# A change to a kernel

A Trainium2 kernel in raw Bass. Each change is traced through the code before it is run; then its result is given, and at the end why.

## The inputs

From the reference program:

~~~python
D_MODEL = 4096
BATCH = 1
SEQ = 256
DEPTH = 1
D_MIX = D_MODEL
MLSTM_WIDTH = D_MIX // 2
MLSTM_HEADS = 4
MLSTM_V_DIM = MLSTM_WIDTH // MLSTM_HEADS
MLSTM_QK_DIM = MLSTM_V_DIM // 2
MLSTM_QK_WIDTH = MLSTM_HEADS * MLSTM_QK_DIM
MLSTM_CHUNK = 64
CONV_WIDTH = 4
NSA_WIDTH = D_MIX - MLSTM_WIDTH
NSA_HEAD_DIM = 128
NSA_HEADS = NSA_WIDTH // NSA_HEAD_DIM
NSA_KV_GROUPS = 4
NSA_HPG = NSA_HEADS // NSA_KV_GROUPS
NSA_KV_WIDTH = NSA_KV_GROUPS * NSA_HEAD_DIM
CMP_BLOCK = 32
CMP_STRIDE = 16
SLC_BLOCK = 64
SLC_TOP_N = 16
WINDOW = 512
QUERY_BLOCK = 64
FORCE_BONUS = 1000.0
REL_BUCKETS = 32
REL_MAX_EXACT = REL_BUCKETS // 2
REL_MAX_DISTANCE = 1024
RMS_EPS = 1e-6
NEG_LOGIT = -1e30
SPLIT_SIZES = (
    MLSTM_QK_WIDTH, MLSTM_QK_WIDTH, MLSTM_WIDTH, MLSTM_WIDTH, MLSTM_WIDTH,
    MLSTM_HEADS, MLSTM_HEADS,
    NSA_WIDTH,
    NSA_KV_WIDTH, NSA_KV_WIDTH,
    NSA_KV_WIDTH, NSA_KV_WIDTH,
    NSA_KV_WIDTH, NSA_KV_WIDTH,
    3 * NSA_HEADS,
    NSA_WIDTH,
)
def setup_inputs(seed: int = 0) -> dict:
    key = jax.random.key(seed)
    ks = jax.random.split(key, 16)
    nrm = jax.random.normal
    f32 = jnp.float32
    return {
        "x": nrm(ks[0], (BATCH, SEQ, D_MODEL), f32),
        "norm_gain": 1.0 + 0.02 * nrm(ks[1], (D_MODEL,), f32),
        "w_in": nrm(ks[2], (D_MODEL, IN_COLS), f32) * D_MODEL ** -0.5,
        "w_conv": nrm(ks[3], (CONV_WIDTH, 2 * MLSTM_QK_WIDTH), f32) * CONV_WIDTH ** -0.5,
        "b_igate": 0.1 * nrm(ks[4], (MLSTM_HEADS,), f32),
        "b_fgate": 3.0 + 0.5 * nrm(ks[5], (MLSTM_HEADS,), f32),
        "mlstm_norm_gain": 1.0 + 0.02 * nrm(ks[6], (MLSTM_WIDTH,), f32),
        "cmp_k_pos": 0.1 * nrm(ks[7], (CMP_BLOCK, NSA_HEAD_DIM), f32),
        "cmp_k_w1": nrm(ks[8], (CMP_BLOCK, NSA_HEAD_DIM, NSA_HEAD_DIM), f32) * (CMP_BLOCK * NSA_HEAD_DIM) ** -0.5,
        "cmp_k_w2": nrm(ks[9], (NSA_HEAD_DIM, NSA_HEAD_DIM), f32) * NSA_HEAD_DIM ** -0.5,
        "cmp_v_pos": 0.1 * nrm(ks[10], (CMP_BLOCK, NSA_HEAD_DIM), f32),
        "cmp_v_w1": nrm(ks[11], (CMP_BLOCK, NSA_HEAD_DIM, NSA_HEAD_DIM), f32) * (CMP_BLOCK * NSA_HEAD_DIM) ** -0.5,
        "cmp_v_w2": nrm(ks[12], (NSA_HEAD_DIM, NSA_HEAD_DIM), f32) * NSA_HEAD_DIM ** -0.5,
        "rel_bias": 0.5 * nrm(ks[13], (REL_BUCKETS, NSA_HEADS), f32),
        "w_out": nrm(ks[14], (D_MIX, D_MODEL), f32) * D_MIX ** -0.5,
        "final_norm_gain": 1.0 + 0.02 * nrm(ks[15], (D_MODEL,), f32),
    }
def setup_inputs(seed=0):
    import zlib
    import numpy as np
    out = dict(_drawn_inputs(seed))
    spreads = {}
    factors = {'norm_gain': 3.787,
     'b_igate': 8.0,
     'mlstm_norm_gain': 7.184,
     'cmp_k_pos': 8.0,
     'cmp_k_w1': 2.716,
     'cmp_k_w2': 2.771,
     'cmp_v_pos': 5.289,
     'final_norm_gain': 2.826}
    for name, (base, spread) in spreads.items():
        noise = np.random.default_rng([zlib.crc32(name.encode()), seed]).standard_normal(out[name].shape)
        drawn = base * np.exp(spread * noise) if base else spread * noise
        out[name] = jnp.asarray(drawn.astype(out[name].dtype))
    for name, factor in factors.items():
        out[name] = (out[name] * factor).astype(out[name].dtype)
    return out
~~~

## The kernel

This version passes the check below. Parts that the changes do not touch are left out, as marked.

~~~python
import math
from contextlib import ExitStack
import numpy as np
import concourse.bass as bass
from concourse import mybir
F32 = mybir.dt.float32
F32R = mybir.dt.float32r
ALU = mybir.AluOpType
ACT = mybir.ActivationFunctionType
AX = mybir.AxisListType.X
P = 128
T = 256
TT = T // P
D = 4096
KT_IN = D // P
BW = 512
PAIRS = KT_IN // 2
RING = 4
LOADED = 32
LOOKAHEAD = 3
# ... lines 21 to 37 left out
SMALL_PAIRS, CMP_PAIRS = 4, 4
EXTRA = SMALL_PAIRS + 2 * CMP_PAIRS
SMALL_K = KT_IN // SMALL_PAIRS
CMP_PL = CMP_S // CMP_PAIRS
MIXED = 2
def mixed_block():
    steps, extras = [], list(range(EXTRA))
    for c in range(PAIRS):
        if c % 2 == 1 or c >= 2 * SMALL_PAIRS:
            steps.append((extras.pop(0), None))
        steps.append((None, c))
    assert not extras
    return [(MIXED * PAIRS + j, *step) for j, step in enumerate(steps)]
UNIT0, UNIT_STEP, UNITS = 3, 3, HPG * TT
TOE = 383
NP16 = 16
CHUNKS = T // CMP_S
CIN = GROUPS * T + CMP_L
# ... lines 56 to 62 stand in the diff
class Count:
    def __init__(self):
        self.base, self.n, self.i, self.per = 0, 0, None, 0
    def enter(self, i, per):
        self.base, self.n, self.i, self.per = self.base + self.n, 0, i, per
    def leave(self, turns):
        assert self.n == self.per, (self.n, self.per)
        self.base, self.n, self.i = self.base + self.per * turns, 0, None
    def value(self):
        v = self.base + self.n
# ... lines 73 to 79 stand in the diff
        def sb(name, cols, dt=F32, parts=P):
            return ctx.enter_context(nc.sbuf_tensor(name, [parts, cols], dt))
        def sem(name):
            return ctx.enter_context(nc.semaphore(name))
# ... lines 84 to 91 stand in the diff
        w_raw = sb("w_raw", RING * 2 * BW)
        w_split = sb("w_split", 2 * RING * 2 * BW, F32R)[:, :].rearrange("p (s c) -> p s c", s=2)
        w_hi, w_lo = w_split[:, 0], w_split[:, 1]
        KIB = 1024
        arena_start = (nc.sbuf_base + 31) // 32 * 32
        sb("arena", (32 * KIB + 55552) // 4)
        def at(name, kib, cols, dt=F32, parts=P):
            return nc.alloc_sbuf_tensor_at(name, [parts, cols], dt,
                                           offset=arena_start + int(kib * KIB))
        wide = at("wide", 0, TT * D)
        x_nat = wide[:, :].rearrange("p (a d) -> p a d", a=TT)
        mix_a = wide[:, 0:D].rearrange("p (a c) -> p a c", a=TT)
        mix_m = wide[:, D:2 * D].rearrange("p (a c) -> p a c", a=TT)
        res = x_nat
        cin = [[at(f"cmp_{kind}_{part}", (2 * i + j) * 5.5, CIN, F32R)[:, :]
                for j, part in enumerate(("hi", "lo"))] for i, kind in enumerate("kv")]
        def by_group(m):
            return m[:, 0:GROUPS * T].rearrange("p (g t) -> p g t", t=T)
        k_hi, k_lo = [at(n, 16 + 8 * i, 2 * GROUPS * T, F32R)[:, :].rearrange(
            "p (j g t) -> p j g t", j=2, g=GROUPS) for i, n in enumerate(("k_hi", "k_lo"))]
        Z = 32
# ... lines 113 to 143 left out
        sw_hi, sw_lo = [at(n, Z + 51.25 + 1.5 * i, 384, F32R) for i, n in enumerate(("sw_hi", "sw_lo"))]
        gain_f = at("gain_f", Z + 16, D)
        xres = at("xres", Z + 32, 2 * TT * BW)[:, :].rearrange("p (n a c) -> p n a c", n=2, a=TT)
        junk = at("junk", Z + 36, 1024)
        warm = at("warm", Z + 46, BW, F32R)
        hid_n = at("hid_n", Z + 43, 2 * 2 * P, parts=ROWS)
        hid = at("hid", Z + 40, 2 * 64)
        hid_e = at("hid_e", Z + 40.5, 2 * 64)
        a_row = at("a_row", Z + 41, T, parts=4)
        m_row = at("m_row", Z + 42, T, parts=4)
        c128 = sb("c128", consts.shape[1])
        const = {}
        o = 0
        for name, n in CONST_COLS:
            const[name] = c128[:, o:o + n]
            o += n
        ident, tri, diag_mask = const["ident"], const["tri"], const["diag_mask"]
        cmp_01 = const["cmp_01"].rearrange("p (a n) -> p a n", a=TT)
# ... lines 162 to 168 stand in the diff
        ss = sb("ss", TT)
        rstd = sb("rstd", TT)
        m_half = sb("m_half", TT)
        eps_m = sb("eps_m", TT)
        inv_m = sb("inv_m", TT)
        def by_head(name, n=HEADS_M):
            return sb(name, TT * n)[:, :].rearrange("p (a n) -> p a n", a=TT)
        small = by_head("small", N_SMALL)
        g_sig = by_head("g_sig", N_GATE)
        f_abs, log_f, f_cum = by_head("f_abs"), by_head("log_f"), by_head("f_cum")
        a_col, e_neg_m = by_head("a_col"), by_head("e_neg_m")
        m_neg = sb("m_neg", TT * HEADS_M)[:, :].rearrange("p (h a) -> p h a", a=TT)
        hid_b = sb("hid_b", 2)
        kc_split = sb("kc_split", 2 * GROUPS * NP16, F32R)[:, :].rearrange("p (s c) -> p s c", s=2)
        kc_hi, kc_lo = kc_split[:, 0], kc_split[:, 1]
        nmax = sb("nmax", 3)
        rsum = sb("rsum", 3)
        coef = sb("coef", 3)
        den = sb("den", TT)
        ssm = sb("ssm", TT)
        hr = sb("hr", TT)
        ssf = by_head("ssf", N_OUT)
        fr = sb("fr", TT)
        spare = sb("spare", 3)
        acc = [[bank("acc_a0"), bank("acc_a1")], [bank("acc_b0"), bank("acc_b1")]]
        bx, by, bz, bv = bank("bank_x"), bank("bank_y"), bank("bank_z"), bank("bank_v")
        def halves(t):
# ... lines 196 to 202 stand in the diff
        warm_set = sem("warm_set")
        consts_in = sem("consts_in")
        w_loaded = [sem(f"w_loaded{i}") for i in range(RING)]
        hi_done = sem("hi_done")
        lo_done = sem("lo_done")
        pe_used = sem("pe_used")
        acc0_full = sem("acc0_full")
        acc0_free = sem("acc0_free")
        acc1_free = sem("acc1_free")
        act_chain = sem("act_chain")
        dve_chain = sem("dve_chain")
        pool_chain = sem("pool_chain")
        pre_pe, pre_dve, pre_act, pre_pool = [sem(f"pre_{e}") for e in ("pe", "dve", "act", "pool")]
        ht_ready = sem("ht_ready")
        ht_hi = sem("ht_hi")
        ht_lo = sem("ht_lo")
        toe_in = sem("toe_in")
        tr_done = sem("tr_done")
# ... lines 221 to 278 left out
        XC = 512
        T_CK, T_CV, T_SK, T_WK, T_AQ, T_MQK = 0, 1, 2, 3, 4, 8
        def piece_map(*entries):
            found = {}
            for slot, piece in entries:
                found.setdefault(slot, []).append(piece)
            return found
        @block.sync
        def _(sp):
            def slot_of(s, k=0, n=2):
                return w_raw[:, (2 * s + k) * BW:(2 * s + k + n) * BW]
            def fetch(q, s, cols=2 * BW):
                if not isinstance(q, int) or q >= RING:
                    sp.wait_ge(lo_done, q - RING + 1)
                sp.dma_start(slot_of(s)[:, 0:cols], w_all[bass.ds(q * P, P), 0:cols]
                             ).then_inc(w_loaded[s], LOADED)
            def fetch_x(i):
                sp.dma_start(x_nat[:, :, i * XC:(i + 1) * XC],
# ... lines 297 to 305 stand in the diff
            fetch_xt(0)
            sp.dma_start(slot_of(0, 0, 1), w_all[0:P, 0:BW]).then_inc(half_in, 16)
            sp.dma_start(slot_of(0, 1, 1), w_all[0:P, BW:2 * BW]
                         ).then_inc(w_loaded[0], LOADED)
# ... lines 310 to 323 stand in the diff
            for q in range(PAIRS, 2 * PAIRS):
                fetch(q, q % RING)
            for q, i, _ in mixed_block():
                fetch(q, q % RING, SMALL_K * N_SMALL if i is not None and i < SMALL_PAIRS else 2 * BW)
            with sp.Fori(MIXED + 1, B_OUT + N_OUT) as b:
                for c in range(PAIRS):
                    fetch(b * PAIRS + (c + EXTRA), c % RING)
            y_dram = out[0].rearrange("(a p) d -> p a d", p=P)
            for t, done in enumerate((y0_done, y1_done)):
                for i in range(4):
                    cols = slice(i * Y_COLS, (i + 1) * Y_COLS)
                    sp.wait_ge(done, i + 1)
                    if (t, i) == (0, 3):
                        sp.wait_ge(y0_last, 1)
                    sp.dma_start(y_dram[:, t, cols], res[:, t, cols]).then_inc(stored, 16)
            sp.wait_ge(stored, 2 * 4 * 16)
        @block.tensor
        def _(pe):
# ... lines 342 to 349 left out
            def wide(parity, t, kk, s, k):
                cols = slice((2 * s + k) * BW, (2 * s + k + 1) * BW)
                toks = slice(t * P, (t + 1) * P)
                return passes(acc[parity][t][:, :], (lhs_hi[:, kk, toks], lhs_lo[:, kk, toks]),
                              (w_hi[:, cols], w_lo[:, cols]), kk == 0, kk == KT_IN - 1)
            def pair(b, c, parity, free=None):
                s = c % RING
                pe.wait_ge(lo_done, b * PAIRS + (c + extra + 1))
# ... lines 358 to 364 left out
                last.then_inc(pe_used, 1)
            def stream(b, parity, pieces=None):
                free = None
                if not isinstance(b, int) or b >= 2:
                    free = ((acc0_free, b - 1), (acc1_free, b - 1))
                for c in range(PAIRS):
                    for piece in (pieces or {}).get(c, ()):
                        piece()
                    pair(b, c, parity, free)
            def transpose_stage(event, b):
                pe.wait_ge(acc0_free, b + 1)
                pe.wait_ge(acc1_free, b + 1)
                if not isinstance(event, int) or event > 0:
                    pe.wait_ge(tr_lo, event)
                for cc in range(4):
                    for t in range(TT):
                        o = (cc % 2) * T + t * P
                        last = pe.transpose((bv, bx)[cc // 2][:, o:o + P],
                                            stage[:, t, cc * P:(cc + 1) * P], ident)
                last.then_inc(tr_done, 1)
# ... lines 385 to 414 stand in the diff
            stream(1, 1, {6: [lambda: transpose_stage(T_CK, 0)]})
            def small_pair(q, i):
                for t in range(TT):
                    for k in range(SMALL_K):
                        kk = i * SMALL_K + k
                        col = (q % RING) * 2 * BW + k * N_SMALL
                        toks = slice(t * P, (t + 1) * P)
                        yield two_products((by, bz)[t][:, :], N_SMALL,
                                           (lhs_hi[:, kk, toks], lhs_lo[:, kk, toks]),
                                           w_split[:, :, col:col + N_SMALL],
                                           kk == 0, kk == KT_IN - 1)
            def compressor_pair(q, j, i):
                for m in range(CMP_PL):
                    at_ = i * CMP_PL + m
                    cols = slice((q % RING) * 2 * BW, (q % RING + 1) * 2 * BW)
                    yield passes((bx, bv)[j][0:ROWS, 0:2 * P].rearrange("p (h e) -> p h e", h=2),
                                 [part[:, at_:at_ + (ROWS - 1) * CMP_S + 1:CMP_S]
                                  for part in cin[j]],
                                 [w[:, cols].rearrange("p (h c) -> p h c", h=2)[
                                     :, :, m * P:(m + 1) * P] for w in (w_hi, w_lo)],
                                 at_ == 0, at_ == CMP_S - 1)
            def narrow_products(q, i):
# ... lines 437 to 439 left out
                pe.wait_ge(lo_done, q + 1)
# ... lines 441 to 443 left out
            for n, (q, i, c) in enumerate(steps):
# ... lines 445 to 455 left out
                pe.wait_ge(lo_done, q + 1)
                for t in range(TT):
                    if c == 0:
                        pe.wait_ge((acc0_free, acc1_free)[t], MIXED - 1)
                    for k in range(2):
                        for _ in range(share):
                            last = next(narrow)
                        if closes and (t, k) == (TT - 1, 1):
                            last.then_inc(pe_used, 1)
# ... lines 465 to 467 left out
                last.then_inc(pe_used, 1)
# ... lines 469 to 605 left out
            def mix_t(c):
# ... lines 607 to 614 left out
                if c >= 2:
                    pe.wait_ge(ht_lo, PAIRS + c - 1)
# ... lines 617 to 625 left out
            for c in range(PAIRS):
                if MIX_LATE <= c < MIX_LATE + PAIRS - MIX_EARLY:
                    mix_t(MIX_EARLY + c - MIX_LATE)
                pe.wait_ge(ht_lo, PAIRS + c + 1)
# ... lines 630 to 640 left out
            for t in range(TT):
                for c in range(PAIRS - RING, PAIRS):
                    if t == 0:
                        pe.wait_ge(lo_done, (N_OUT - 1 + B_OUT) * PAIRS + (c + extra + 1))
                    for k in range(2):
                        last = wide(1, t, 2 * c + k, c % RING, k)
                    if t == 1:
                        last.then_inc(pe_used, 1)
# ... lines 649 to 651 left out
        def _(act):
# ... lines 653 to 658 left out
            def split(q, s, turn):
                if not isinstance(q, int) or q >= RING:
                    act.wait_ge(pe_used, q - RING + 1)
                act.wait_ge(w_loaded[s], turn)
                cols = slice(s * 2 * BW, (s + 1) * 2 * BW)
                act.activation(w_hi[:, cols], w_raw[:, cols], ACT.Copy).then_inc(hi_done, 1)
            def slot(b, c):
                n = c + LOOKAHEAD + extra
                split(b * PAIRS + n, n % RING,
                      b * (PAIRS // RING * LOADED) + LOADED * (n // RING + 1))
            def take(b, parity, dst):
                act.wait_ge(acc0_full, b + 1)
                act.activation(dst, acc[parity][0][:, :], ACT.Copy,
                               scale=rstd[:, 0:1]).then_inc(acc0_free, 1)
            def stream(b, pieces=None, first=False):
                for c in range(PAIRS):
                    if not first:
                        slot(b, c)
                    for piece in (pieces or {}).get(c, ()):
                        piece()
                    if first:
                        slot(b, c)
            def tiles(t):
                return t.rearrange("p (g t) -> p g t", t=T)
            def transposed(event, dst):
                act.wait_ge(tr_done, event + 1)
                act.activation(dst(0), tiles(bv[:, :]), ACT.Copy)
                act.activation(dst(1), tiles(bx[:, :]), ACT.Copy).then_inc(tr_hi, 1)
            def staged_values(b, dst):
# ... lines 688 to 695 stand in the diff
                        act.wait_ge(xt_in[i], 16)
                for kk in (2 * c, 2 * c + 1):
                    last = act.activation(lhs_hi[:, kk, :], x_t[:, kk, :], ACT.Copy,
                                          scale=gain_t[:, kk:kk + 1])
                last.then_inc(ht_hi, 1)
            def mix_hi(c):
                act.wait_ge(ht_ready, c + 1)
                act.wait_ge(pe_used, (B_OUT - 1) * PAIRS + (EXTRA + 1) + c)
                for k in range(2):
                    kk = 2 * c + k
# ... lines 706 to 713 stand in the diff
            act.activation(w_hi[:, BW:2 * BW], w_raw[:, BW:2 * BW], ACT.Copy).then_inc(hi_done, 1)
            first_hi(1)
            split(1, 1, LOADED)
            first_hi(2)
            split(2, 2, LOADED)
            for c in range(PAIRS):
                if c + 3 < PAIRS:
                    first_hi(c + 3)
                slot(0, c)
                if c >= PAIRS - 8:
                    i, t = divmod(c - (PAIRS - 8), 2)
                    act.wait_ge(x_in[2 * i], 16)
                    act.wait_ge(x_in[2 * i + 1], 16)
# ... lines 727 to 733 stand in the diff
            def positions_hi():
                act.activation(cin[0][0][:, GROUPS * T:], pos_t[:, 0:CMP_L], ACT.Copy)
                act.activation(cin[1][0][:, GROUPS * T:], pos_t[:, CMP_L:2 * CMP_L], ACT.Copy
                               ).then_inc(pre_act, 1)
            stream(1, {7: [lambda: transposed(T_CK, lambda i: by_group(cin[0][0])[:, 2 * i:2 * i + 2, :])],
                       10: [positions_hi]})
            act.wait_ge(tr_done, T_CK + 1)
            take(1, 1, stage[:, 0, :])
            def small_exponentials():
                act.wait_ge(pre_dve, 4)
                act.activation(g_sig[:, :, :], small[:, :, N_IF:], ACT.Exp, scale=-1.0
                               ).then_inc(pre_act, 1)
                link(act.activation(log_f[:, :, :], f_abs[:, :, :], ACT.Exp, scale=-1.0))
                act.activation(log_f[:, :, :], log_f[:, :, :], ACT.Ln, bias=1.0
                               ).then_inc(pre_act, 1)
            def hidden_exponentials():
                act.wait_ge(pre_dve, 5)
                act.activation(hid_e[:, :], hid[:, :], ACT.Exp, scale=-1.0).then_inc(pre_act, 1)
            def compressed_hi():
                act.wait_ge(pre_pe, 2)
                act.activation(kc_hi[:, :], by[:, 0:GROUPS * NP16], ACT.Copy)
                act.activation(vc_hi[0:N_CMP, :], bz[0:N_CMP, :], ACT.Copy).then_inc(pre_act, 1)
            def e_neg_m_exp():
                act.wait_ge(pre_dve, 10)
                act.activation(e_neg_m[:, :, :], e_neg_m[:, :, :], ACT.Exp, scale=-1.0
                               ).then_inc(pre_act, 1)
            for j, (q, _, _) in enumerate(mixed_block()):
                q += LOOKAHEAD
# ... lines 762 to 781 left out
            def group_pieces(g, last):
# ... lines 783 to 791 left out
                def weights_hi(u):
                    n = P * (u % TT + 1)
                    act.wait_ge(pt_ready, g * UNITS + u + 1)
                    act.activation(halves(pt_hi)[:, :, 0:n], halves(bz)[:, :, 0:n], ACT.Copy)
                    act.activation(pct_hi[0:N_CMP, :], bv[0:N_CMP, 2 * P:3 * P],
                                   ACT.Copy).then_inc(pt_hi_done, 1)
# ... lines 798 to 828 left out
            def head_pieces(h):
                b = 4 * h + B_MLSTM
                def conv_inputs():
                    act.wait_ge(tr_done, h + (T_MQK + 1))
                    act.activation(conv_in[:, 0:2, 3:PADT], tiles(bv[:, :]),
                                   ACT.Copy).then_inc(tr_hi, 1)
# ... lines 835 to 846 left out
                def qk_hi_part():
                    act.wait_ge(qk_done, h + 1)
                    act.activation(qk_hi[:, :, :], qk[:, :, :], ACT.Copy).then_inc(qk_hi_done, 1)
                def sw_hi_part():
                    act.wait_ge(sw_done, h + 1)
                    act.activation(sw_hi[:, :], sw[:, :], ACT.Copy).then_inc(sw_hi_done, 1)
# ... lines 853 to 900 left out
            for c in range(PAIRS):
# ... lines 902 to 906 left out
                if c == 9:
# ... lines 908 to 910 left out
                    act.dma_start(gain_f[:, :], final_norm_gain.rearrange("(o n) -> o n", o=1)
                                  .broadcast_to([P, D])).then_inc(gf_in, 16)
            def out_block(n, i, last=False):
                for c in range(PAIRS - LOOKAHEAD if last else PAIRS):
# ... lines 915 to 929 left out
            for i in range(4):
                cols = slice(i * Y_COLS, min((i + 1) * Y_COLS, LAST))
                act.activation(res[:, 0, cols], res[:, 0, cols], ACT.Copy,
# ... lines 933 to 936 left out
        def _(dve):
# ... lines 938 to 943 left out
            def lo(q, s):
                dve.wait_ge(hi_done, q + 1)
                cols = slice(s * 2 * BW, (s + 1) * 2 * BW)
                dve.tensor_tensor(w_lo[:, cols], w_raw[:, cols], w_hi[:, cols].bitcast(F32),
                                  ALU.subtract).then_inc(lo_done, 1)
            def slot(b, c):
                n = c + LOOKAHEAD + extra
                lo(b * PAIRS + n, n % RING)
            def take(b, parity, dst):
                dve.wait_ge(pe_used, b * PAIRS + (PAIRS + extra))
                dve.tensor_scalar(dst, acc[parity][1][:, :], rstd[:, 1:2], None,
                                  ALU.mult).then_inc(acc1_free, 1)
# ... lines 956 to 975 left out
                dve.wait_ge(v_split_hi, event + 1)
                dve.tensor_tensor(dst, stage[:, :, :], hi.bitcast(F32), ALU.subtract
                                  ).then_inc(v_split_lo, 1)
            def sigmoid(ready, buf, done, slots):
                flat_buf = flat(buf)
                def piece(i):
                    if i == 0:
                        dve.wait_ge(*ready)
                        link(dve.tensor_scalar(flat_buf, flat_buf, 1.0, None, ALU.add))
                    part = flat_buf[:, i * 256:(i + 1) * 256]
                    last = dve.reciprocal(part, part)
                    if i == 3:
                        last.then_inc(done, 1)
                return [(n, lambda i=i: piece(i)) for i, n in enumerate(slots)]
            dve.memset(warm[:, :].bitcast(F32), 1.0).then_inc(warm_set, 1)
            dve.memset(m_half[:, :], -0.5)
            dve.memset(eps_m[:, :], V_M * EPS)
            dve.memset(inv_m[:, :], 1.0 / V_M)
# ... lines 994 to 1007 stand in the diff
                        lhs_lo[:, kk, :], (by, bz)[c % 2][:, k * T:(k + 1) * T],
# ... lines 1009 to 1014 stand in the diff
                              ALU.subtract).then_inc(half_lo, 1)
            dve.wait_ge(hi_done, 1)
            dve.tensor_tensor(w_lo[:, BW:2 * BW], w_raw[:, BW:2 * BW],
                              w_hi[:, BW:2 * BW].bitcast(F32), ALU.subtract).then_inc(lo_done, 1)
            first_lo(1)
            lo(1, 1)
            first_lo(2)
            lo(2, 2)
            for c in range(PAIRS):
                if c + 3 < PAIRS:
                    first_lo(c + 3)
                slot(0, c)
            dve.wait_ge(consts_in, 16)
            dve.wait_ge(pre_act, 1)
            dve.tensor_reduce(ss[:, :], ss8[:, :, :], AX, ALU.add).then_inc(pre_dve, 1)
            dve.wait_ge(pre_pool, 1)
            take(0, 0, stage[:, 1, :])
            def positions_lo():
                dve.wait_ge(pre_act, 2)
# ... lines 1034 to 1042 left out
            def small_columns():
                dve.wait_ge(pe_used, (MIXED + 1) * PAIRS + EXTRA)
# ... lines 1045 to 1048 left out
                for t in range(TT):
                    last = dve.tensor_scalar(small[:, t, :], (by, bz)[t][:, 0:N_SMALL],
                                             rstd[:, t:t + 1], None, ALU.mult)
                link(last)
                for t in range(TT):
                    last = dve.scalar_tensor_tensor(
                        small[:, t, :], (by, bz)[t][:, N_SMALL:2 * N_SMALL], rstd[:, t:t + 1],
                        small[:, t, :], ALU.mult, ALU.add)
# ... lines 1057 to 1061 left out
                dve.scalar_tensor_tensor(f_abs[:, :, :], small[:, :, HEADS_M:N_IF], -1.0,
                                         small[:, :, HEADS_M:N_IF], ALU.mult, ALU.max
# ... lines 1064 to 1084 left out
            def sigmoids():
                dve.wait_ge(pre_act, 5)
# ... lines 1087 to 1093 left out
            def decay_columns():
# ... lines 1095 to 1098 left out
                dve.wait_ge(pre_act, 6)
# ... lines 1100 to 1108 left out
            def stabiliser():
                dve.wait_ge(pre_pe, 5)
                m = bx[:, 8:16].rearrange("p (a h) -> p a h", a=TT)
                dve.tensor_scalar(m_neg.rearrange("p h a -> p a h"), m, -1.0, None, ALU.mult)
                dve.tensor_tensor(e_neg_m[:, :, :], f_cum[:, :, :], m, ALU.add
                                  ).then_inc(pre_dve, 1)
            for j, (q, _, _) in enumerate(mixed_block()):
                q += LOOKAHEAD
# ... lines 1117 to 1136 left out
            def group_pieces(g):
                def logits(u):
# ... lines 1139 to 1145 left out
                    dve.scalar_tensor_tensor(
                        lg_c, by[:, 0:N_CMP], DH ** -0.5,
                        bias_c[:, t, :, bass.ds(g * HPG + hh, 1)].rearrange("p n o -> p (n o)"),
                        ALU.mult, ALU.add)
                    link(dve.scalar_tensor_tensor(
                        halves(lg)[:, :, 0:n], halves(bx)[:, :, 0:n], DH ** -0.5,
                        toe[:, (hh + 1) * T - n:(hh + 1) * T].unsqueeze(1)
                        .broadcast_to([P, 2, n]), ALU.mult, ALU.add))
                    link(dve.scalar_tensor_tensor(lg_c, by[:, NP16:NP16 + N_CMP], DH ** -0.5, lg_c,
                                                  ALU.mult, ALU.add))
# ... lines 1156 to 1164 left out
                def weights(u):
# ... lines 1166 to 1170 left out
                    link(dve.tensor_tensor(coef[:, :], coef[:, :], flat(g_sig)[
                        :, bass.ds(3 * (g * HPG + hh) + t * N_GATE, 3)], ALU.mult))
                    for b in range(2):
                        dve.tensor_scalar(halves(lg)[:, b, 0:n], halves(lg)[:, b, 0:n],
                                          coef[:, 1 + b:2 + b], None, ALU.mult)
                    dve.scalar_tensor_tensor(lg[:, 512:512 + N_CMP], lg[:, 512:512 + N_CMP],
                                             coef[:, 0:1], cmp_01[:, t, :], ALU.mult, ALU.mult
# ... lines 1178 to 1225 left out
            def head_pieces(h):
                b = 4 * h + B_MLSTM
                def conv_inputs():
                    dve.wait_ge(tr_hi, h + (T_MQK + 1))
                    link(dve.tensor_copy(conv_in[:, 2:4, 3:PADT], tiles(bx[:, :])))
                    dve.memset(spare[:, 2:3], 0.0).then_inc(tr_lo, 1)
                def conv(j):
                    for c in range(4):
                        w = conv_w[:, bass.ds(h * 8 + ((c // 2) * 8 + c % 2) * 4 + j, 1)]
                        if j == 0:
                            last = dve.tensor_scalar(qk[:, c, :], conv_in[:, c, 0:T], w, None,
                                                     ALU.mult)
                        else:
                            last = dve.scalar_tensor_tensor(
                                qk[:, c, :], conv_in[:, c, j:j + T], w, qk[:, c, :], ALU.mult,
# ... lines 1241 to 1249 left out
                def scores():
                    dve.wait_ge(st_ready, h + 1)
                    dve.wait_ge(wexp_done, h + 1)
                    dve.scalar_tensor_tensor(sw[:, :], bx[:, 0:384], QK_M ** -0.5, wexp[:, :],
                                             ALU.mult, ALU.mult).then_inc(sw_done, 1)
# ... lines 1255 to 1258 left out
                def normalise(t):
                    if t == 0:
                        dve.wait_ge(num_ready, h + 1)
                        link(dve.tensor_copy(den[:, :], bv[:, 0:2 * TT:2]))
                        link(dve.scalar_tensor_tensor(den[:, :], den[:, :], -1.0, den[:, :],
                                                      ALU.mult, ALU.max))
# ... lines 1265 to 1267 left out
                    last = dve.tensor_scalar(hm[:, t, :], (by, bz)[t][:, :], den[:, t:t + 1], None,
                                             ALU.mult)
                    if t == 1:
                        last.then_inc(hm_done, 1)
                def output_gate():
                    dve.wait_ge(hm_done, h + 1)
                    dve.wait_ge(mo_r, h + 1)
                    dve.tensor_tensor(hm[:, :, :], hm[:, :, :], ebuf[:, :, :],
                                      ALU.mult).then_inc(ho_done, 1)
# ... lines 1277 to 1289 left out
            def head_output(h):
                dve.wait_ge(mz_done, h + 1)
                for t in range(TT):
                    last = dve.scalar_tensor_tensor(mix_m[:, t, bass.ds(h * BW, BW)], hm[:, t, :],
                                                    hr[:, t:t + 1], gate_buf[:, t, :],
                                                    ALU.mult, ALU.mult)
# ... lines 1296 to 1312 left out
            def add_residual(n, i, parity, turn, tiles=range(TT)):
                cols = bass.ds(n * BW, BW)
                for t in tiles:
# ... lines 1316 to 1318 left out
                    else:
                        dve.wait_ge(pe_used, n * PAIRS + ((B_OUT + 1) * PAIRS + EXTRA))
                    dve.tensor_tensor(res[:, t, cols], acc[parity][t][:, :], xres[:, i, t, :],
# ... lines 1322 to 1339 left out
            for c in range(PAIRS - LOOKAHEAD):
# ... lines 1341 to 1344 left out
            def last_columns(t):
                return dve.scalar_tensor_tensor(res[:, t, LAST:], res[:, t, LAST:], fr[:, t:t + 1],
                                                gain_f[:, LAST:], ALU.mult, ALU.mult)
# ... lines 1348 to 1354 left out
            for i in range(4):
                cols = slice(i * Y_COLS, min((i + 1) * Y_COLS, LAST))
                last = dve.tensor_scalar(res[:, 1, cols], res[:, 1, cols], fr[:, 1:2], None,
                                         ALU.mult)
# ... lines 1359 to 1362 left out
        def _(pool):
# ... lines 1364 to 1368 left out
            def rsqrt_mean(dst, src, n, power):
                link(pool.tensor_scalar(dst, src, 1.0 / n, EPS, ALU.mult, ALU.add))
# ... lines 1371 to 1375 left out
            pool.tensor_tensor(hid[:, :], hid[:, :], hid_e[:, :], ALU.mult
                               ).then_inc(pre_pool, 1)
            def group(g):
                pool.wait_ge(az_r, g + 1)
                pool.tensor_tensor(gate_buf[:, :, :], gate_buf[:, :, :], ebuf[:, :, :], ALU.mult
# ... lines 1381 to 1384 left out
                pool.tensor_tensor(dst, dst, gate_buf[:, :, :], ALU.mult).then_inc(az_free, 1)
# ... lines 1386 to 1388 left out
            def head(h):
                pool.wait_ge(conv_r, h + 1)
                pool.tensor_tensor(qk[:, :, :], qk[:, :, :], qk_sig, ALU.mult
# ... lines 1392 to 1394 left out
                link(pool.tensor_tensor(hr[:, :], hr[:, :], inv_m[:, :], ALU.mult))
                pool.tensor_tensor(hr[:, :], hr[:, :], m_half[:, :], ALU.pow).then_inc(hr_done, 1)
                pool.wait_ge(mz_r, h + 1)
                pool.tensor_tensor(gate_buf[:, :, :], stage[:, :, :], ebuf[:, :, :], ALU.mult
# ... lines 1399 to 1405 left out
            with pool.Fori(0, N_OUT - 1) as n:
                pool.wait_ge(sq_done, n + 1)
                for t in range(TT):
                    dst = res[:, t, bass.ds(n * BW, BW)]
                    last = pool.tensor_tensor(dst, dst, gain_f[:, bass.ds(n * BW, BW)], ALU.mult)
# ... lines 1411 to 1417 left out
def buckets(dist):
    n = np.maximum(dist, 0)
    exact = BUCKETS // 2
    nf = np.maximum(n, exact).astype(np.float32)
    large = exact + (np.log(nf / np.float32(exact)) / np.float32(math.log(1024 / exact))
                     * np.float32(BUCKETS - exact)).astype(np.int32)
    return np.where(n < exact, n, np.minimum(large, BUCKETS - 1))
def constants(mlstm_norm_gain, cmp_k_pos, cmp_v_pos, w_conv, cmp_k_w2, cmp_v_w2, b_igate, b_fgate,
              rel_bias):
    s, t = np.arange(P)[:, None], np.arange(P)[None, :]
    tri = (s <= t).astype(np.float32)
    end = np.arange(N_CMP) * CMP_S + CMP_L - 1
    dist = np.arange(T)[:, None] - end[None, :]
    def by_token(a):
        return a.reshape(TT, P, -1).transpose(1, 0, 2).reshape(P, -1)
    bias_c = np.where((dist >= 0)[:, :, None], rel_bias[buckets(dist)], np.float32(NEG))
    found = dict(
        ident=np.eye(P, dtype=np.float32), tri=tri,
        diag_mask=np.where(tri > 0, np.float32(0), np.float32(NEG)),
        cmp_01=by_token((dist >= 0).astype(np.float32)),
        gain_mix=np.concatenate([np.ones((P, KT_IN // 2), np.float32),
                                 mlstm_norm_gain.reshape(KT_IN // 2, P).T], axis=1),
        pos=np.concatenate([cmp_k_pos.T, cmp_v_pos.T], axis=1),
        conv=w_conv.reshape(4, 16, P).transpose(2, 1, 0).reshape(P, 64),
        w2=np.concatenate([cmp_k_w2, cmp_v_w2], axis=1),
        b_if=np.broadcast_to(np.concatenate([b_igate, b_fgate]), (P, N_IF)),
        bias_c=by_token(bias_c))
    assert all(found[name].shape == (P, n) for name, n in CONST_COLS)
    return np.concatenate([found[name] for name, _ in CONST_COLS], axis=1).astype(np.float32)
def key_bias(rel_bias):
    dist = T - P + np.arange(P)[:, None] - np.arange(T)[None, :]
    toe = np.where((dist >= 0)[:, :, None], rel_bias[buckets(dist)], np.float32(NEG))
    return toe.transpose(0, 2, 1).reshape(P, HEADS_A * T).astype(np.float32)
def weight_stream(w_in, w_out, cmp_k_w1, cmp_v_w1):
    def block(w, col, order=range(PAIRS)):
        pairs = w[:, col].reshape(PAIRS, 2, P, BW).transpose(0, 2, 1, 3).reshape(PAIRS, P, 2 * BW)
        return [pairs[c] for c in order]
    def run(start):
        return np.arange(start, start + BW)
    def extra(i):
        found = np.zeros((P, 2 * BW), w_in.dtype)
        if i < SMALL_PAIRS:
            rows = w_in[i * SMALL_K * P:(i + 1) * SMALL_K * P]
            small = np.concatenate([rows[:, C_IF:C_IF + N_IF], rows[:, C_GATE:C_GATE + N_GATE]], axis=1)
            found[:, 0:SMALL_K * N_SMALL] = small.reshape(SMALL_K, P, N_SMALL).transpose(
                1, 0, 2).reshape(P, -1)
            return found
        j, i = divmod(i - SMALL_PAIRS, CMP_PAIRS)
        w1 = (cmp_k_w1, cmp_v_w1)[j].reshape(2, CMP_PAIRS, CMP_PL, P, P)[:, i]
        return w1.transpose(2, 0, 1, 3).reshape(P, 2 * BW)
# ... lines 1468 to 1472 left out
        pairs += block(w_in, run(C_AZ + g * BW))
        if g < GROUPS - 1:
            pairs += block(w_in, run(C_AQ + (g + 1) * BW))
    for h in range(HEADS_M):
        q_k = np.concatenate([start + h * QK_M + np.arange(QK_M) for start in (C_MQ, C_MK)])
        pairs += block(w_in, q_k)
        for col in (C_MV, C_MO, C_MZ):
            pairs += block(w_in, run(col + h * BW))
    for n in range(N_OUT):
        pairs += block(w_out, run(n * BW), [(c + PAIRS // 2) % PAIRS for c in range(PAIRS)])
    return np.concatenate(pairs)
def kernel(x, norm_gain, w_in, w_conv, b_igate, b_fgate, mlstm_norm_gain,
           cmp_k_pos, cmp_k_w1, cmp_k_w2, cmp_v_pos, cmp_v_w1, cmp_v_w2,
           rel_bias, w_out, final_norm_gain):
    import concourse.bacc as bacc
    from concourse.bass_utils import run_bass_kernel_spmd
    (x, norm_gain, w_conv, b_igate, b_fgate, mlstm_norm_gain, cmp_k_pos, cmp_v_pos, cmp_k_w2,
     cmp_v_w2, rel_bias) = map(np.asarray, (
# ... lines 1491 to 1498 stand in the diff
        toe_bias=key_bias(rel_bias))
    nc = bacc.Bacc("TRN2", target_bir_lowering=False, num_devices=1)
    feed, args = {}, []
    for name, a in arrays.items():
        a = np.ascontiguousarray(a)
        feed[f"in_{name}"] = a
        args.append(nc.dram_tensor(f"in_{name}", a.shape, mybir.dt.from_np(a.dtype),
                                   kind="ExternalInput").ap())
    out = nc.dram_tensor("out_y", (1, T, D), F32, kind="ExternalOutput").ap()
    hybrid_layer(nc, *args, out)
    r = run_bass_kernel_spmd(nc, [feed], core_ids=[0])
    return r.results[0]["out_y"]
~~~

## The check

Each version is built for the chip and then run in the instruction-level simulator with its race detector on. The run must end, and the outputs must be finite and agree with the reference within bounds. A version can fail by a data race, a semaphore race, a deadlock, NaN or inf, wrong values, a read of memory that it has not written, or a refusal by the build. The simulator fills memory that was never written with NaN and refuses most reads of bytes that still belong to an earlier tile. The race detector takes semaphore waits and drains, with what follows from them, as order. Queue order serves between TensorE's matmuls and transposes, except in the row-tile case below; on another engine it does not order a compute instruction's write after an earlier compute instruction's read, whatever the distance. It also counts as data races, when nothing orders them, two engines on one PSUM bank and 32-partition quadrant, reads included; two matmuls from different row tiles of one tiling mode into one bank and quadrant; and two Pool instructions in which different Q7 cores both read or both write the same 16 partitions, the cores being counted from each operand's start partition. A wait on an engine's compute instruction covers its earlier compute instructions. Most reads of SBUF or PSUM bytes last written under another tensor's name are refused, padding included.

## Change 1, to the kernel above

~~~diff
--- before.py
+++ after.py
@@ -56,7 +56,7 @@
 ROWS = CIN // CMP_S
 MIX_EARLY, MIX_LATE = PAIRS - 2, 11
 WARM = 8
-XT_CHUNKS = ((0, 2), (2, 4), (4, 8), (8, 12), (12, 16), (16, 24), (24, 32))
+XT_CHUNKS = ((0, 2), (2, 4), (4, 6), (6, 8), (8, 12), (12, 16), (16, 24), (24, 32))
 CONST_COLS = (("ident", P), ("tri", P), ("diag_mask", P), ("cmp_01", TT * N_CMP),
               ("gain_mix", KT_IN), ("pos", 2 * CMP_L), ("conv", 16 * 4), ("w2", 2 * P),
               ("b_if", N_IF), ("bias_c", TT * N_CMP * HEADS_A))
@@ -73,7 +73,7 @@
         return v if self.i is None else self.i * self.per + v
 def flat(ap):
     return ap.rearrange("p a b -> p (a b)")
-def hybrid_layer(nc, x, x_cols_first, gains, w_all, final_norm_gain,
+def hybrid_layer(nc, x, x_cols_first, w_all, final_norm_gain,
                  consts, toe_bias, out):
     ctx = ExitStack()
     with ctx:
@@ -84,8 +84,11 @@
         def bank(name):
             return ctx.enter_context(nc.psum_tensor(name, [P, 512], F32))
         lhs_hi = sb("lhs_hi", KT_IN * T, F32R)[:, :].rearrange("p (k t) -> p k t", t=T)
-        lhs_lo_start = (nc.sbuf_base + 31) // 32 * 32
-        sb("lhs_lo_space", KT_IN * T + 8)
+        gain_start = (nc.sbuf_base + 31) // 32 * 32
+        lhs_lo_start = gain_start + 4 * KT_IN
+        sb("lhs_lo_space", KT_IN + KT_IN * T)
+        gain_t = nc.alloc_sbuf_tensor_at("gain_t", [P, KT_IN], F32, offset=gain_start)
+        first_x = nc.alloc_sbuf_tensor_at("first_x", [P, KT_IN + 2 * T], F32, offset=gain_start)
         lhs_lo, x_t = [nc.alloc_sbuf_tensor_at(name, [P, KT_IN * T], dt, offset=lhs_lo_start)[:, :]
                        .rearrange("p (k t) -> p k t", t=T)
                        for name, dt in (("lhs_lo", F32R), ("x_t", F32))]
@@ -162,7 +165,6 @@
         gain_mix, pos_t, conv_w = const["gain_mix"], const["pos"], const["conv"]
         w2, b_if = const["w2"], const["b_if"]
         bias_c = const["bias_c"].rearrange("p (a n h) -> p a n h", a=TT, h=HEADS_A)
-        gain_t = sb("gain_t", KT_IN)
         ones = sb("ones", P)
         ones_r = sb("ones_r", 2, F32R)
         ss8 = sb("ss8", TT * 4)[:, :].rearrange("p (a n) -> p a n", a=TT)
@@ -196,7 +198,7 @@
             return t[:, 0:512].rearrange("p (b s) -> p b s", b=2)
         x_in = [sem(f"x_in{i}") for i in range(8)]
         xt_in = [sem(f"xt_in{i}") for i in range(len(XT_CHUNKS))]
-        gain_in = sem("gain_in")
+        first_x_hi = sem("first_x_hi")
         half_in = sem("half_in")
         half_hi = sem("half_hi")
         half_lo = sem("half_lo")
@@ -297,9 +299,13 @@
                              x[0, :, i * XC:(i + 1) * XC].rearrange("(a p) d -> p a d", p=P)
                              ).then_inc(x_in[i], 16)
             def fetch_xt(i):
+                if i == 0:
+                    sp.dma_start(first_x[:, :], x_cols_first[:, 0:KT_IN + 2 * T]
+                                 ).then_inc(xt_in[i], 16)
+                    return
                 ks = slice(*XT_CHUNKS[i])
-                sp.dma_start(x_t[:, ks, :], x_cols_first.rearrange("p (k t) -> p k t", t=T)[:, ks, :]
-                             ).then_inc(xt_in[i], 16)
+                sp.dma_start(x_t[:, ks, :], x_cols_first[:, KT_IN:].rearrange(
+                    "p (k t) -> p k t", t=T)[:, ks, :]).then_inc(xt_in[i], 16)
             def fetch_first(*pairs):
                 for q in pairs:
                     fetch(q, q % RING)
@@ -310,14 +316,17 @@
             fetch_xt(1)
             fetch_first(1)
             fetch_xt(2)
-            fetch_first(2, 3)
+            fetch_first(2)
             fetch_xt(3)
+            fetch_first(3)
             fetch_xt(4)
+            fetch_xt(5)
             fetch_first(4)
-            fetch_xt(5)
+            fetch_xt(6)
             fetch_first(5, 6)
-            fetch_xt(6)
+            fetch_xt(7)
             fetch_first(7)
+            sp.dma_start(c128[:, :], consts).then_inc(consts_in, 16)
             for i in range(8):
                 fetch_first(8 + i)
                 fetch_x(i)
@@ -385,30 +394,44 @@
             pe.wait_ge(warm_set, 1)
             for _ in range(WARM):
                 pe.matmul(bv[:, :], warm[:, 0:P], warm[:, :], start=True, stop=True)
-            def first_pair():
+            def early_pair(c):
+                a = [[[m[:, 2 * c + k, t * P:(t + 1) * P] for m in (lhs_hi, lhs_lo)]
+                      for t in range(TT)] for k in range(2)]
+                w = [[m[:, (2 * c + k) * BW:(2 * c + k + 1) * BW] for m in (w_hi, w_lo)]
+                     for k in range(2)]
+                def products(k, i, j):
+                    for t in range(TT):
+                        last = pe.matmul(acc[0][t][:, :], a[k][t][i], w[k][j],
+                                         start=(c, k, i, j) == (0, 0, 0, 0), stop=False)
+                    return last
+                if c == 0:
+                    pe.wait_ge(first_x_hi, 1)
+                    pe.wait_ge(half_hi, 1)
+                    products(0, 0, 0)
+                    pe.wait_ge(ht_lo, 1)
+                    products(0, 1, 0)
+                    pe.wait_ge(half_lo, 1)
+                    products(0, 0, 1)
+                    pe.wait_ge(hi_done, 1)
+                    products(1, 0, 0)
+                    products(1, 1, 0)
+                    pe.wait_ge(lo_done, 1)
+                    products(1, 0, 1).then_inc(pe_used, 1)
+                    return
+                pe.wait_ge(ht_hi, c)
+                pe.wait_ge(hi_done, c + 1)
                 for k in range(2):
-                    w = [m[:, k * BW:(k + 1) * BW] for m in (w_hi, w_lo)]
-                    a = [[m[:, k, t * P:(t + 1) * P] for m in (lhs_hi, lhs_lo)] for t in range(TT)]
-                    if k == 0:
-                        pe.wait_ge(ht_hi, 1)
-                        pe.wait_ge(half_hi, 1)
-                    else:
-                        pe.wait_ge(hi_done, 1)
-                    for t in range(TT):
-                        pe.matmul(acc[0][t][:, :], a[t][0], w[0], start=k == 0, stop=False)
-                    if k == 0:
-                        pe.wait_ge(ht_lo, 1)
-                    for t in range(TT):
-                        pe.matmul(acc[0][t][:, :], a[t][1], w[0], start=False, stop=False)
-                    if k == 0:
-                        pe.wait_ge(half_lo, 1)
-                    else:
-                        pe.wait_ge(lo_done, 1)
-                    for t in range(TT):
-                        last = pe.matmul(acc[0][t][:, :], a[t][0], w[1], start=False, stop=False)
+                    products(k, 0, 0)
+                pe.wait_ge(ht_lo, c + 1)
+                for k in range(2):
+                    products(k, 1, 0)
+                pe.wait_ge(lo_done, c + 1)
+                for k in range(2):
+                    last = products(k, 0, 1)
                 last.then_inc(pe_used, 1)
-            first_pair()
-            for c in range(1, PAIRS):
+            for c in range(LOOKAHEAD):
+                early_pair(c)
+            for c in range(LOOKAHEAD, PAIRS):
                 pe.wait_ge(ht_lo, c + 1)
                 pair(0, c, 0)
             pe.wait_ge(consts_in, 16)
@@ -688,8 +711,8 @@
                 act.wait_ge(acc1_free, b + 1)
                 act.wait_ge(acc0_free, b + 1)
                 act.activation(dst, stage[:, :, :], ACT.Copy).then_inc(v_split_hi, 1)
-            act.dma_start(gain_t[:, :], gains).then_inc(gain_in, 16)
-            act.dma_start(c128[:, :], consts).then_inc(consts_in, 16)
+            act.wait_ge(warm_set, 1)
+            act.activation(spare[:, 1:2], warm[:, 0:1].bitcast(F32), ACT.Copy)
             def first_hi(c):
                 for i, (first, _) in enumerate(XT_CHUNKS):
                     if first == 2 * c:
@@ -706,8 +729,6 @@
                     last = act.activation(lhs_hi[:, kk, :], (by, bz)[c % 2][:, k * T:(k + 1) * T],
                                           ACT.Copy, scale=gain_mix[:, kk:kk + 1])
                 last.then_inc(ht_hi, 1)
-            act.wait_ge(gain_in, 16)
-            first_hi(0)
             act.wait_ge(half_in, 16)
             act.activation(w_hi[:, 0:BW], w_raw[:, 0:BW], ACT.Copy).then_inc(half_hi, 1)
             act.wait_ge(w_loaded[0], LOADED)
@@ -727,7 +748,7 @@
                     link(act.activation(junk[:, :], x_nat[:, t, i * 1024:(i + 1) * 1024],
                                         ACT.Square, accum_out=ss8[:, t, i:i + 1]))
             act.wait_ge(consts_in, 16)
-            act.activation(spare[:, 1:2], gain_t[:, 0:1], ACT.Copy).then_inc(pre_act, 1)
+            act.activation(spare[:, 2:3], gain_t[:, 0:1], ACT.Copy).then_inc(pre_act, 1)
             act.wait_ge(pre_pool, 1)
             take(0, 0, stage[:, 0, :])
             act.dma_start(toe[:, :], toe_bias[:, 0:HPG * T]).then_inc(toe_in, 16)
@@ -994,14 +1015,17 @@
             dve.memset(ones_r[:, :].bitcast(F32), 1.0)
             dve.memset(ones[:, :], 1.0)
             def first_lo(c):
-                dve.wait_ge(ht_hi, c + 1)
+                if c == 0:
+                    dve.wait_ge(first_x_hi, 1)
+                else:
+                    dve.wait_ge(ht_hi, c)
                 for kk in (2 * c, 2 * c + 1):
                     last = dve.scalar_tensor_tensor(
                         lhs_lo[:, kk, :], x_t[:, kk, :], gain_t[:, kk:kk + 1],
                         lhs_hi[:, kk, :].bitcast(F32), ALU.mult, ALU.subtract)
                 last.then_inc(ht_lo, 1)
             def mix_lo(c):
-                dve.wait_ge(ht_hi, PAIRS + c + 1)
+                dve.wait_ge(ht_hi, PAIRS + c)
                 for k in range(2):
                     kk = 2 * c + k
                     last = dve.scalar_tensor_tensor(
@@ -1009,6 +1033,11 @@
                         gain_mix[:, kk:kk + 1], lhs_hi[:, kk, :].bitcast(F32), ALU.mult,
                         ALU.subtract)
                 last.then_inc(ht_lo, 1)
+            dve.wait_ge(xt_in[0], 16)
+            for kk in range(2):
+                last = dve.tensor_scalar(lhs_hi[:, kk, :], x_t[:, kk, :], gain_t[:, kk:kk + 1],
+                                         None, ALU.mult)
+            last.then_inc(first_x_hi, 1)
             first_lo(0)
             dve.wait_ge(half_hi, 1)
             dve.tensor_tensor(w_lo[:, 0:BW], w_raw[:, 0:BW], w_hi[:, 0:BW].bitcast(F32),
@@ -1491,8 +1520,9 @@
          x, norm_gain, w_conv, b_igate, b_fgate, mlstm_norm_gain, cmp_k_pos, cmp_v_pos, cmp_k_w2,
          cmp_v_w2, rel_bias))
     arrays = dict(
-        x=x, x_cols_first=x[0].T.reshape(KT_IN, P, T).transpose(1, 0, 2).reshape(P, KT_IN * T),
-        gains=norm_gain.reshape(KT_IN, P).T,
+        x=x, x_cols_first=np.concatenate(
+            [norm_gain.reshape(KT_IN, P).T,
+             x[0].T.reshape(KT_IN, P, T).transpose(1, 0, 2).reshape(P, KT_IN * T)], axis=1),
         w_all=weight_stream(*map(np.asarray, (w_in, w_out, cmp_k_w1, cmp_v_w1))), final_norm_gain=final_norm_gain,
         consts=constants(mlstm_norm_gain, cmp_k_pos, cmp_v_pos, w_conv, cmp_k_w2, cmp_v_w2,
                          b_igate, b_fgate, rel_bias),
~~~

### Trace

1. The diff, in order.
- `XT_CHUNKS` goes from 7 to 8 entries: (4,8) becomes (4,6) and (6,8). `xt_in` gets 8 semaphores.
- The `gains` argument goes; the gains now lead `x_cols_first`.
- `lhs_lo_space` becomes `KT_IN + KT_IN * T` columns. `gain_t` moves to `gain_start`, a new tensor `first_x` of 544 columns starts there too, and `lhs_lo`/`x_t` follow 128 bytes on. The old `gain_t` goes.
- `gain_in` is replaced by `first_x_hi`.
- `fetch_xt(0)` writes `first_x`; the other chunks skip `KT_IN` source columns. SP's order changes, and `c128` is loaded from SP.
- PE: `first_pair` becomes `early_pair(c)` for c = 0, 1, 2, on `acc[0]`.
- ACT: both early DMAs go, a one-column copy of `warm` to `spare[:, 1:2]` comes in, the `gain_in` wait and `first_hi(0)` go, and the later dummy copy writes `spare[:, 2:3]`.
- DVE: computes `lhs_hi` tiles 0 and 1; `first_lo` and `mix_lo` lower their `ht_hi` counts by one.
- Host: `x_cols_first` is gains and x concatenated on axis 1.

2. Chunks. `first_hi(1)` finds first = 2 at i = 1, `first_hi(2)` finds 4 at i = 2, `first_hi(3)` finds 6 at i = 3, `first_hi(4)` finds 8 at i = 4, and `first_hi(12)` finds 24 at i = 7. SP calls `fetch_xt` for 0 to 7 once each. Coverage of tiles 0 to 31 is complete, so the split closes.

3. Layout. `gain_t` takes bytes 0 to 127 from `gain_start`. `x_t` starts at 128. `first_x` takes 544 × 4 = 2176 bytes: 128 of gains and 2048 of x, which is exactly tiles 0 and 1 (2 × 256 × 4). The reserved space is 128 + 32768 bytes. The old 32 bytes of slack are gone. Does rounding overrun the space? `lhs_hi` is 32768 bytes, a multiple of 32, so the answer depends on where it starts, on allocations before it and on the allocator's alignment, all not printed. Nothing printed shows an overrun. Total growth is negative or tiny, as a 128-byte `gain_t` goes elsewhere.

4. Source. The host array is [128, 32 + 8192]. `x_cols_first[:, 0:544]` has the gains and x tiles 0 and 1, in the order of `first_x`. `x_cols_first[:, KT_IN:]` rearranged by k gives the right tile for chunk 1, tiles 2 and 3. Values agree.

5. Who writes the bytes read at the start, and under which name? The only write of tiles 0 and 1 of x is `sp.dma_start(first_x[:, :], ...)`. For i == 0 the function returns before the `x_t` DMA. The write therefore goes in under `first_x`. The first reader is DVE, after `dve.wait_ge(xt_in[0], 16)`: `dve.tensor_scalar(lhs_hi[:, kk, :], x_t[:, kk, :], gain_t[:, kk:kk + 1], ...)` with kk = 0. It reads `x_t` bytes 128 to 1151 from `gain_start`, and `gain_t` bytes 0 to 3. All were last written under `first_x`. These are three separate `alloc_sbuf_tensor_at` tensors, not views of one handle.

6. Is there any earlier write under `x_t` or `gain_t`? The old `act.dma_start(gain_t[:, :], gains)` is removed, and no printed line writes `gain_t` at all. `x_t` is written only for chunks 1 to 7. So the check's rule, that most reads of bytes last written under another tensor's name are refused, is met by the first DVE instruction after the wait.

7. Did the old aliasing of `lhs_lo` and `x_t` already do this? `x_t` was written by its DMA, read as `x_t`, then overwritten as `lhs_lo` and read as `lhs_lo`. Each read followed a write under its own name. The new overlap is different in kind: write under one name, read under two others.

8. DVE order at the start. `first_lo(0)` writes `lhs_lo` over `x_t` tiles 0 and 1, which the new `tensor_scalar` pair read. DVE queue order does not cover that, but `dve.wait_ge(first_x_hi, 1)` follows the increment on the second instruction, and a wait on it covers the first. It also orders the read of `lhs_hi`. Closed.

9. ACT and the gains. Does ACT order its first read of `gain_t` after the DMA on `xt_in[0]`? The `gain_in` wait is gone. Its waits are now `warm_set` 1, `half_in` 16, `w_loaded[0]` and, in `first_hi(1)`, `xt_in[1]` 16. `warm_set` is incremented by a DVE memset that precedes the `xt_in[0]` wait, so nothing follows from it. The others come from different SP DMAs. The Trainium skill's DMA page says that completion is not FIFO per issuing engine and that two DMAs on one queue are not ordered. The split of pair 1 has q = 1 < RING, hence no `pe_used` wait. So `scale=gain_t[:, 2:3]` for kk = 2 is unordered with the DMA write of the gains: a second fault, a data race on SBUF, independent of the name issue.

10. `ht_hi` counts. DVE's tile pair 0 no longer increments it, so pair c leaves it at c and all 16 pairs leave 15. `first_lo(1)` waits 1, `first_lo(15)` waits 15. `mix_hi(0)` brings it to 16, and `mix_lo(0)` waits PAIRS + 0 = 16; `mix_lo(15)` waits 31. Printed PE waits elsewhere use `ht_lo`, still incremented for c = 0. Closed.

11. PE. `early_pair(0)` starts each bank once, at (0,0,0,0) for t = 0 and 1, and all other products have start False. Each k gets hi·hi, lo·hi and hi·lo, six matmuls per t. `pe.wait_ge(hi_done, 1)` and `lo_done` 1 cover the second weight half. For c = 1 the waits are `ht_hi` 1, `hi_done` 2, `ht_lo` 2, `lo_done` 2; for c = 2 they are 2, 3, 3, 3. Columns `(2c + k) * BW` match slot c. Each pair adds one to `pe_used`. The loop resumes at 3. Closed.

12. ACT copies. `warm` is set under its own name and guarded by `warm_set`. The two dummy copies write different `spare` columns, so no write-after-write arises between them. The later DVE memset of `spare[:, 2:3]` follows `pre_act` 1, carried by that copy. The `consts_in` waits on ACT, DVE and PE remain, with one SP increment of 16. Closed.

13. Ranking. The `first_x` overlap is met on every schedule, at the first DVE read after `xt_in[0]`. The unordered `gain_t` read on ACT comes later, after the half-slot weight copies. The forecast is a refused read of `x_t` and `gain_t` bytes that still belong to `first_x`, with the ACT race as the next fault and the main alternative.

Verdict before the run: it reads memory that it has not written, or goes out of bounds (chance of passing: 4 in 100).

### Result

The version read memory that it had not written, or went out of bounds.

~~~text
RuntimeError: Attempt to read data for sbuf tensor x_t_52 (id: 11) accessed memory that's potentially conflicting with
  - first_x_50 (line 91, 
~~~

## Trying a fix

Step 5 found it: the refused read is of `x_t_52`, and the owner is `first_x_50`, line 91; the message is cut after that. One tensor must own gains and x, with three views. Step 9's race needs an ACT wait on `xt_in[0]`.

~~~diff
--- before.py
+++ after.py
@@ -88,9 +88,10 @@
         lhs_lo_start = gain_start + 4 * KT_IN
         sb("lhs_lo_space", KT_IN + KT_IN * T)
-        gain_t = nc.alloc_sbuf_tensor_at("gain_t", [P, KT_IN], F32, offset=gain_start)
-        first_x = nc.alloc_sbuf_tensor_at("first_x", [P, KT_IN + 2 * T], F32, offset=gain_start)
-        lhs_lo, x_t = [nc.alloc_sbuf_tensor_at(name, [P, KT_IN * T], dt, offset=lhs_lo_start)[:, :]
-                       .rearrange("p (k t) -> p k t", t=T)
-                       for name, dt in (("lhs_lo", F32R), ("x_t", F32))]
+        x_space = nc.alloc_sbuf_tensor_at("x_t", [P, KT_IN + KT_IN * T], F32, offset=gain_start)
+        gain_t = x_space[:, 0:KT_IN]
+        first_x = x_space[:, 0:KT_IN + 2 * T]
+        x_t = x_space[:, KT_IN:KT_IN + KT_IN * T].rearrange("p (k t) -> p k t", t=T)
+        lhs_lo = nc.alloc_sbuf_tensor_at("lhs_lo", [P, KT_IN * T], F32R, offset=lhs_lo_start)[:, :] \
+            .rearrange("p (k t) -> p k t", t=T)
         w_raw = sb("w_raw", RING * 2 * BW)
         w_split = sb("w_split", 2 * RING * 2 * BW, F32R)[:, :].rearrange("p (s c) -> p s c", s=2)
@@ -734,4 +735,5 @@
             act.wait_ge(w_loaded[0], LOADED)
             act.activation(w_hi[:, BW:2 * BW], w_raw[:, BW:2 * BW], ACT.Copy).then_inc(hi_done, 1)
+            act.wait_ge(xt_in[0], 16)
             first_hi(1)
             split(1, 1, LOADED)
~~~

The first DMA and the reads of gains and x now go through one tensor, so ownership agrees. It spans 32896 bytes per partition, the reserved total, and `lhs_lo` still starts 128 bytes in. The ACT wait orders every `gain_t` read behind the gains and adds no increment. The remaining risk is a left-out use of `spare`, `warm` or `ht_hi`, or ownership tracked more coarsely than bytes, since `lhs_lo` overlaps only part of the wider tensor. Passing is likelier. Chance of passing: 85 in 100.

The patched version passed the check.

The run confirms that one tensor for the gains and x meets the name rule; the patched version was not run on a chip. That hunk leaves addresses and bytes the same, so it only quiets the check. "Step 9's race needs an ACT wait" is too strong: by the Trainium skill's DMA page the wait on `xt_in[1]` already covers the gains. The added wait is likely spare order. No part of the change is given up.

## Why change 1 failed

The deciding rule comes from the check: most reads of bytes last written under another tensor's name are refused. Before the change `gain_t` and `x_t` lay apart and each was filled by a DMA under its own name.

The message does not name the instruction; likely it is the first `dve.tensor_scalar`. By the code's layout the DVE reads, made after the completion wait, would find the right bytes on a chip. Only the checker objects to this fault.

The trace in hindsight. Steps 5 and 6 decided it: the right write, the right reader and the right rule, with correct byte counts.

Step 9 is right that `first_hi(1)` waits on `xt_in[1]`, not `xt_in[0]`, before it reads `gain_t`. It took from the Trainium skill's DMA page only that completion is not FIFO in general and that two DMAs on one queue are not ordered. The same page says that each engine's semaphore increment lands only after every earlier write from that engine, and that a 128-partition transfer uses all 16 engines. Both loads are issued by SP over 128 partitions, the gains first. By that page `xt_in[1]` at 16 also covers the gains, and step 9's "unordered" does not follow (inferred; the chip was not run).

Step 13's "the ACT race as the next fault" was not put to the test by the try, which added the wait together with the name repair.

Step 3 left the lost 32 bytes of slack open; the patched version keeps the same reservation and passes.

To carry over. When one DMA is made to fill bytes that are read under other names, check that each read goes through a view of the tensor under which those bytes were last written. When a DMA's own semaphore wait is removed, check that each engine reading its bytes still has a wait that covers the DMA that now carries them.
